# A change to a kernel

A Trainium2 kernel in raw Bass. Each change is traced through the code before it is run; then its result is given, and at the end why.

## The inputs

From the reference program:

~~~python
D_MODEL = 1024
BATCH = 1
SEQ = 512
DEPTH = 1
D_MIX = D_MODEL
D_A = D_MIX // 2
D_B = D_MIX - D_A
CHUNK = 128
H_A = 4
HD_A = D_A // H_A
H_B = 4
HD_B = D_B // H_B
CONV_W = 31
D_FF = 4 * D_MODEL
IN_COLS = 2 * D_A + 2 * D_B
EPS = 1e-6
HEAD_DIM = 64
DSA_HEADS = 8
DIFF_HEADS = 4
DIFF_DIM = 64
IDX_HEADS = 8
IDX_DIM = 64
TOPK_MAX = 256
D_FF_2 = 4 * D_MODEL
ROPE_THETA = 10000.0
Q_BLOCK = 128
NEG = -1e30
DSA_W = DSA_HEADS * HEAD_DIM
DIFF_W = DIFF_HEADS * 2 * DIFF_DIM
MIX_W = DSA_W + DIFF_W
IN_SIZES = (DSA_W, DSA_W, DSA_W,
            IDX_HEADS * IDX_DIM, IDX_DIM, IDX_HEADS,
            DIFF_W, DIFF_W, DIFF_W)
IN_COLS_2 = int(sum(IN_SIZES))
SPLIT_POINTS = tuple(int(v) for v in np.cumsum(IN_SIZES)[:-1])
f32 = jnp.float32
_drawn_inputs = setup_inputs
def setup_inputs(seed=0):
    out = dict(first_inputs(seed))
    for name, value in second_inputs(seed + 1).items():
        if name != "x":
            out[name + "_2"] = value
    return out
def setup_inputs(seed=0):
    import zlib
    import numpy as np
    out = dict(_drawn_inputs(seed))
    spreads = {}
    factors = {'sgu_ln_g': 9.54,
     'sgu_ln_b': 23.607,
     'conv_ln_b': 3.391,
     'g_post_mix_2': 3.989,
     'g_pre_mlp_2': 12.617,
     'g_post_mlp_2': 45.136,
     'g_diff_sub_2': 12.129,
     'lambda_q1_2': 43.528,
     'lambda_k1_2': 200.0,
     'lambda_q2_2': 2.781,
     'sgu_b': 3.059}
    for name, (base, spread) in spreads.items():
        noise = np.random.default_rng([zlib.crc32(name.encode()), seed]).standard_normal(out[name].shape)
        drawn = base * np.exp(spread * noise) if base else spread * noise
        out[name] = __import__('jax').numpy.asarray(drawn.astype(out[name].dtype))
    for name, factor in factors.items():
        out[name] = (out[name] * factor).astype(out[name].dtype)
    return out
~~~

## The kernel

This version passes the check below. Parts that the changes do not touch are left out, as marked.

~~~python
from contextlib import ExitStack
import math
import numpy as np
import concourse.bass as bass
from concourse import mybir
F32 = mybir.dt.float32
F32R = mybir.dt.float32r
ALU = mybir.AluOpType
ACT = mybir.ActivationFunctionType
P = 128
D = 1024
S = 512
KT = D // P
TB = S // P
FF = 4 * D
FT = FF // P
FH = FT // 2
# ... lines 18 to 43 left out
C_IDXK = C_FF1 + 4 * FH
C_QI = C_IDXK + 1
# ... lines 46 to 51 left out
C_FF2 = C_OUT2 + 8
# ... lines 53 to 55 left out
E_P2 = E_FF1 + 2 * FH
E_VD = E_P2 + 13
# ... lines 58 to 67 left out
PIECES = {19: 1, 20: 1, 21: 1, 27: 2, 30: 2, 31: 2, 32: 2}
# ... lines 69 to 79 left out
def pieces_at(n):
    if n < min(PIECES):
        return range(0)
    first = sum(PIECES.get(m, 3) for m in range(min(PIECES), n))
    return range(first, first + PIECES.get(n, 3))
# ... lines 85 to 89 left out
def rope_tokens(g):
    return LATER if g < 2 else slice(0, S)
# ... lines 92 to 100 left out
for _name, _n in (("norm1", 8), ("norm2", 8), ("final", 8), ("pre_mix", 8), ("post_mix", 8),
                  ("pre_mlp", 8), ("conv_b", 4), ("conv_g", 4), ("conv_lb", 4),
# ... lines 103 to 105 left out
NCOLS = _at
ROW_BS, ROW_LAM = 0, S
NROWS = S + 4 * HD
# ... lines 109 to 116 stand in the diff
def run_of(p):
    return next(run for run in range(len(PAIR_RUNS)) if p in pairs_of(run))
def place_in(p):
# ... lines 120 to 124 left out
def slot_of(p, role):
    first, _, count = PAIR_RUNS[run_of(p)]
    return (first + 2 * count + role) % SLOTS
def free_at(p, role):
    first = PAIR_RUNS[run_of(p)][0]
    return first - SLOTS + (slot_of(p, role) - first) % SLOTS + 1
def evacuations(f):
    return E_FF1 + f if f < 2 * FH else E_FF2 + f - 2 * FH
def square_bank(p):
    return 3 if p in (pairs_of(2)[-1], pairs_of(3)[-1]) else 5
def build(nc, a):
    ctx = ExitStack()
    with ctx:
# ... lines 138 to 146 left out
        def sem(name):
            return ctx.enter_context(nc.semaphore(name))
# ... lines 149 to 184 left out
        tmp = [sb(f"tmp{i}", [P, S]) for i in range(4)]
# ... lines 186 to 217 left out
        ropey = at("ropey", [P, 2, 2, S], F32, ul_at + 16384)
        probs4 = at("probs4", [P, 4, S], F32, ul_at + 24576)
        ym = at("ym", [P, KT, S], F32, uh_at + 8192)
        y0, y1 = x[:, 0:TB], x[:, TB:2 * TB]
        x4_rows = nc.dram_tensor("x4_rows", (TB, P, D), F32, kind="Internal").ap()
        post = at("post", [P, D], F32, behind + 8192)
# ... lines 224 to 236 left out
        cosr = at("cosr", [P, S], F32, behind + 10240)
        sinr = at("sinr", [P, S], F32, behind + 12288)
# ... lines 239 to 246 left out
        bank = [ctx.enter_context(nc.psum_tensor(f"bank{i}", [P, S], F32)) for i in range(8)]
# ... lines 248 to 265 left out
        high_ready, split_ready, chunk_done = sem("high_ready"), sem("split_ready"), sem("chunk_done")
# ... lines 267 to 269 left out
        sums_done, totals_ready, sd_ready, rn_ready, bc_done, bc_used = (
            sem("sums_done"), sem("totals_ready"), sem("sd_ready"), sem("rn_ready"), sem("bc_done"), sem("bc_used"))
        xh_ready, xl_ready, sq_ready, sq_added = sem("xh_ready"), sem("xl_ready"), sem("sq_ready"), sem("sq_added")
        x1_ready, part_done, conv_pool = sem("x1_ready"), sem("part_done"), sem("conv_pool")
        x1_kept, tap_ready, first_even_done = sem("x1_kept"), sem("tap_ready"), sem("first_even_done")
        evacuated, down_out = sem("evacuated"), sem("down_out")
# ... lines 276 to 288 left out
        scaled_part, t_made, t_rounded, t_ready = (
            sem("scaled_part"), sem("t_made"), sem("t_rounded"), sem("t_ready"))
        sum_made, sum_rounded, sum_ready = sem("sum_made"), sem("sum_rounded"), sem("sum_ready")
        product_done, product_kept, part_added = sem("product_done"), sem("product_kept"), sem("part_added")
        raised, row_scaled = sem("raised"), sem("row_scaled")
        natural_done, even_out_done = sem("natural_done"), sem("even_out_done")
# ... lines 295 to 300 stand in the diff
        logit_done, relu_out, score_step, top_step = (
            sem("logit_done"), sem("relu_out"), sem("score_step"), sem("top_step"))
# ... lines 303 to 313 left out
        first_squares, first_bias, first_gained, last_squares, last_root, last_factor, last_gained, first_scaled = (
            sem("first_squares"), sem("first_bias"), sem("first_gained"), sem("last_squares"), sem("last_root"),
            sem("last_factor"), sem("last_gained"), sem("first_scaled"))
# ... lines 317 to 324 left out
        def product_bank(p, i):
            return bank[(7 * place_in(p) + i + FIRST_BANK[run_of(p)]) % 5][:, EARLY]
# ... lines 327 to 332 left out
        def by_token(ap):
            return ap.rearrange("p (n half) -> p half n", half=2)
        def two(ap):
            return ap.rearrange("p (half n) -> p half n", half=2)
        def quarters(ap, i):
            return two(ap)[:, :, P * i:P * i + P]
        block = ctx.enter_context(nc.Block())
        @block.sync
        def _(sp):
            stream = a["wstream"]
            for k in range(KT):
                if k == 0:
                    sp.dma_start(raw[0][:, 0:512], stream[0][:, 0:512]).then_inc(half_loaded, 16)
                sp.dma_start(x[:, k], a["xT"][k]).then_inc(x_loaded[k], 16)
                if k == 3:
                    sp.dma_start(raw[0][:, 512:], stream[0][:, 512:]).then_inc(raw_loaded[0], 16)
            for c in (1, 2, 3):
                sp.dma_start(raw[c][:], stream[c]).then_inc(raw_loaded[c], 16)
            def load_rounds(first, last):
                with sp.Fori(first, last) as i:
                    for c in range(SLOTS):
                        sp.wait_ge(split_ready, i * SLOTS + (c - SLOTS + 1))
                        sp.dma_start(raw[c][:], stream[bass.ds(i * SLOTS + c, 1), :, :].rearrange("a p n -> (a p) n")
                                     ).then_inc(raw_loaded[c], 16)
            def load(n):
# ... lines 358 to 364 stand in the diff
                    for part in range(2):
                        p0 = 64 * (hh % 2) + 32 * part
                        sp.dma_start(dst[p0:p0 + 32, 2 * m + hh // 2], ropey[32 * hh:32 * hh + 32, g % 2, part]
                                     ).then_inc(rope_moved[g % 2], 16)
            moving = (C_OUT2 - 1) // SLOTS
            def load_range(first, last):
                middle = -(-first // SLOTS)
                for n in range(first, middle * SLOTS):
# ... lines 373 to 376 left out
            def load_behind_pairs(run):
                first, last = chunk_of(pairs_of(run)[0]), chunk_of(pairs_of(run)[-1]) + 2
                for n in range(first + SLOTS, last + SLOTS):
                    sp.wait_ge(sum_made, 4 * (pairs_of(run)[0] + (n - SLOTS - first) // 2 + 1))
# ... lines 381 to 383 left out
            load_range(C_FF1 + FH + SLOTS, C_FF1 + 2 * FH + SLOTS)
            load_behind_pairs(1)
            load_range(C_FF1 + 3 * FH + SLOTS, moving * SLOTS)
# ... lines 387 to 391 left out
            load_range((moving + 3) * SLOTS, C_FF2 + PLAIN + SLOTS)
# ... lines 393 to 396 left out
            def store(t, d):
                ds = slice(512 * d, 512 * d + 512)
                sp.dma_start(a["out"][t][:, ds], x4rows[:, t, ds]).then_inc(stored, 16)
            for t in range(TB):
                if t:
                    sp.wait_ge(pool_result, t)
                    store(t - 1, 0)
                sp.wait_ge(result, t + 1)
                store(t, 1)
            sp.wait_ge(result, TB + 1)
            store(TB - 1, 0)
            sp.wait_ge(stored, 16 * 2 * TB)
        @block.gpsimd
        def _(pool):
# ... lines 411 to 431 left out
            for i in range(4):
# ... lines 433 to 440 left out
                nc.gpsimd.tensor_tensor(wl[0][:, quarter], raw[0][:, quarter], wh[0][:, quarter].bitcast(F32),
                                        ALU.subtract).then_inc(half_split if i < 3 else split_ready, 1)
# ... lines 443 to 590 left out
        def _(pe):
# ... lines 592 to 837 left out
            def out1_last(o):
# ... lines 839 to 844 left out
                if o >= 4:
                    pe.wait_ge(xl_ready, KT + o - 3)
# ... lines 847 to 879 left out
            def feed_first(c0, e0, xl0, i, squares, between=None):
# ... lines 881 to 884 left out
                pe.wait_ge(xl_ready, xl0 + KT)
# ... lines 886 to 895 left out
            def pair(p):
                n, run = chunk_of(p), run_of(p)
                e = evacuations(tile_pair(p))
                alone = place_in(p) == 0
# ... lines 900 to 902 left out
                if alone:
                    pe.wait_ge(evacuated, e - 2)
                    if run == 3:
                        pe.wait_ge(down_out, 16 + TB + 1)
                else:
                    pe.wait_ge(part_added, 5 * p - 3)
                product(out[0], slot[0], 0, lambda k: xh[:, k, EARLY], lambda k: xl[:, k, EARLY]
                        ).then_inc(product_done, 1)
                if alone:
                    if run in (0, 2):
                        pe.wait_ge(t_ready, 16 if run else 6)
                    if run == 3:
                        pe.wait_ge(down_out, 16 + TB + 2)
                else:
                    pe.wait_ge(part_added, 5 * p - 2)
                product(out[1], slot[0], 1, lambda k: xh[:, 4 + k, EARLY], lambda k: xl[:, 4 + k, EARLY]
                        ).then_inc(product_done, 1)
                if run == 3 and alone:
# ... lines 921 to 926 stand in the diff
                else:
                    pe.wait_ge(part_added, 5 * p)
                product(out[2], slot[1], 1, lambda k: t_high[1][:, k], lambda k: t_low[1][:, k]
                        ).then_inc(product_done, 1)
                pe.wait_ge(sum_ready, 4 * p + 2)
                pe.wait_ge(evacuated, e if alone else e - 1)
                product(out[3], slot[1], 0, lambda k: t_high[0][:, k], lambda k: t_low[0][:, k]
# ... lines 934 to 941 stand in the diff
                        ).then_inc(product_done, 1)
                pe.wait_ge(sum_ready, 4 * p + 4)
# ... lines 944 to 947 left out
                pe.wait_ge(part_added, 5 * p + 1)
                product(out[6], slot[3], 0, lambda k: t_high[3][:, k], lambda k: t_low[3][:, k]
                        ).then_inc(chunk_done, 2)
            def spread_kept():
                pe.wait_ge(sum_ready, 4 * len(pairs_of(0)))
                norm_spread(5)
# ... lines 954 to 963 stand in the diff
                    pe.wait_ge(split_ready, dn0 + c + 1)
                    if kk == 0 and h:
                        pe.wait_ge(down_out, 8 * h + o - 1)
                    chunk_transposed((dn0 + c) % SLOTS, bank[4 + o][:], uh, ul, tiles0=8 * kk,
                                     operand=(ul_ready, h * FH + 8 * kk) if o == 0 else None,
                                     start=kk == 0, stop=kk == 1, hooks={0: spread_kept} if c == h == 0 else {})
                with pe.Fori(1, 4) as r:
                    for c in range(4):
                        o, kk = divmod(c, 2)
                        pe.wait_ge(split_ready, r * 4 + (dn0 + c + 1))
                        if kk == 0:
                            pe.wait_ge(down_out, r * 2 + (8 * h + o - 1))
# ... lines 976 to 980 left out
            def project(n, u, operand=None, hooks={}, tokens=slice(0, S)):
                pe.wait_ge(split_ready, n + 1)
                if n == C_QI + 3:
                    pe.wait_ge(down_out, 16)
                else:
                    pe.wait_ge(evacuated, E_P2 + u - 3)
                out = bank[5] if n == C_QI + 3 else bank[u % 4]
                chunk_transposed(n % SLOTS, out[:, tokens], xh, xl, operand=operand, hooks=hooks, tokens=tokens)
            def logits(i0):
                for i in range(i0, i0 + 4):
                    tb, h = 1 + i // HEADS, i % HEADS
                    N = (tb + 1) * P
                    if i in (0, 4):
                        pe.wait_ge(rope_moved[i // 4], 16 * 8)
                    if i == 0:
                        pe.wait_ge(ki_moved, 64)
                        pe.wait_ge(down_out, 16)
                        pe.wait_ge(wnat_ready, 1)
                        pe.wait_ge(evacuated, E_P2 + 5)
                        pe.wait_ge(bc_used, 8)
# ... lines 1001 to 1009 left out
            pe.wait_ge(bc_used, 7)
# ... lines 1011 to 1014 left out
            pe.wait_ge(evacuated, E_P2 + 1)
# ... lines 1016 to 1059 left out
            def values(n):
# ... lines 1061 to 1068 left out
                else:
# ... lines 1070 to 1072 left out
                    elif tb == 0:
                        pe.wait_ge(xl_ready, 3 * KT + 4 + h - 1)
# ... lines 1075 to 1085 left out
            def out2_part(o, k, slot, out):
                pe.wait_ge(xl_ready, 3 * KT + (k + 4) % 8 + 1)
                ws = slice(k % 4 * 256 + o % 2 * P, k % 4 * 256 + o % 2 * P + P)
                return three(out[:], wh[slot][:, ws], wl[slot][:, ws], xh[:, k], xl[:, k], k % 4 == 0, k % 4 == 3)
            def out2_piece(piece):
                o, k = divmod(piece, 4)
                n = C_OUT2 + o // 2
                if k == 0:
# ... lines 1094 to 1097 left out
                    if o == 1:
                        pe.wait_ge(xl_ready, 3 * KT + DIFF_HEADS)
# ... lines 1100 to 1114 left out
            def step(n):
                if n + 2 < TILES:
                    scores(n + 2)
                if n in SPREAD_AT and SPREAD_AT[n] < 2:
                    h = SPREAD_AT[n]
                    pe.wait_ge(bc_used, 8 + h)
# ... lines 1121 to 1129 left out
                if n in SPREAD_AT and SPREAD_AT[n] == 2:
                    pe.wait_ge(bc_used, 10)
                    norm_spread(10)
                if n in SPREAD_AT and SPREAD_AT[n] == 3:
                    pe.wait_ge(xl_ready, 3 * KT + 3)
# ... lines 1135 to 1141 left out
            def out2(m, ks):
                n = C_OUT2 + 4 + m
                pe.wait_ge(split_ready, n + 1)
                if m == 0 and ks[0] == 0:
                    pe.wait_ge(xl_ready, 3 * KT + 4 + 3)
# ... lines 1147 to 1162 left out
            norm_sums_last(12, 5 * KT)
            norm_spread(12)
            keep_warm(WARM_MIDDLE)
# ... lines 1166 to 1172 stand in the diff
                    pe.wait_ge(split_ready, n + 1)
                    if j == 0 and d == 1:
                        pe.wait_ge(evacuated, E_FF2 + (h + 1) * FH)
                    for t in order:
# ... lines 1177 to 1192 stand in the diff
                            mm(out, uh[:, f, ts], low, start=False, stop=False)
                            last = mm(out, ul[:, f, ts], high, start=False, stop=f == 15)
                        if j == 7 and t != order[-1]:
# ... lines 1196 to 1211 left out
            for h in range(2):
                if h == 0:
                    feed_first(C_FF2, E_FF2, 4 * KT, 13, 6 * KT)
                for p in pairs_of(2 + h):
                    pair(p)
                for d in range(2):
                    rows_group(C_FF2 + 2 * FH * h + FH + 8 * d, h, d)
        @block.scalar
        def _(act):
# ... lines 1221 to 1236 left out
            def norm_rb(i, out):
                act.wait_ge(bc_done, i + 1)
                A(out[:], NB[:], ACT.Copy).then_inc(bc_used, 1)
# ... lines 1240 to 1266 left out
            def sigmoid(j):
                act.wait_ge(evacuated, 2 * j + 2)
                A(tmb[j][:], tmp[j][:], ACT.Sigmoid).then_inc(sig_ready, 1)
            def head_in(h):
                act.wait_ge(centered, h + 1)
                if h >= 2:
                    act.wait_ge(bc_used, h)
# ... lines 1274 to 1276 left out
            def head_out(h):
                act.wait_ge(bc_used, h + 2)
# ... lines 1279 to 1287 left out
            def u_gelu(j):
                act.wait_ge(evacuated, E_U + j + 1)
                A(ug[:, j], tmp[j % 2][:], ACT.Gelu).then_inc(u_ready, 1)
# ... lines 1291 to 1361 left out
            for k in range(KT):
                act.wait_ge(x1_ready, k + 1)
                A(two(xh[:, k]), by_token(x1_bank[k % 4][:]), ACT.Copy, scale=col("norm2", k)).then_inc(xh_ready, 1)
                A(two(x[:, k]), by_token(x1_bank[k % 4][:]), ACT.Copy).then_inc(x1_kept, 1)
                act.wait_ge(x1_kept, k + 1)
                square(x[:, k])
            def scaled_parts(k, gain):
                if k % 4 >= 2:
                    act.wait_ge(t_ready, 2 * k - 2)
                for b, part, columns in zip(t_banks[k], (k % 4, 4 + k % 4), (EARLY, LATE)):
                    A(b[:, EARLY], x[:, part, columns], ACT.Copy, scale=col(gain, part)).then_inc(scaled_part, 1)
            def t_round(k):
                act.wait_ge(t_made, 4 * k + 4)
                for sides, b in zip(t_sides, t_banks[k]):
                    A(sides[:, :, 0, k % 4], two(b[:]), ACT.Copy).then_inc(t_rounded, 1)
# ... lines 1377 to 1385 left out
            def keep_product(p):
                act.wait_ge(product_done, 6 * p + 1)
                if place_in(p):
                    act.wait_ge(part_added, 5 * p - 3)
                A(two(first_product(p)), by_token(product_bank(p, 0)), ACT.Copy).then_inc(product_kept, 1)
            def raise_tile(p, i):
                f = tile_pair(p) + i
                act.wait_ge(evacuated, evacuations(f) + 1)
                A(pair_buffer(p, i), pair_buffer(p, i), ACT.Relu).then_inc(raised, 1)
                act.wait_ge(raised, 2 * p + i + 1)
                A(uh[:, f % FH], pair_buffer(p, i), ACT.Square).then_inc(uh_ready, 1)
# ... lines 1397 to 1400 left out
            def plain_tiles(c0, first, norm, k0, p, gain):
                def evacuate(c):
                    act.wait_ge(chunk_done, c0 + c + 1)
                    act.wait_ge(ul_ready, first + c - 1) if c >= 2 else act.wait_ge(sq_added, 6 * KT if first else 2 * KT)
                    A(two(sq[c % 2][:]), by_token(bank[c % 4][:]), ACT.Relu).then_inc(evacuated, 1)
                def squared(c):
# ... lines 1407 to 1416 stand in the diff
                t_round(k0)
                evacuate(0)
                t_round(k0 + 1)
                scaled_parts(k0 + 2, gain)
                squared(0)
                evacuate(1)
                scaled_parts(k0 + 3, gain)
                t_round(k0 + 2)
                squared(1)
                evacuate(2)
                t_round(k0 + 3)
# ... lines 1428 to 1439 left out
            def pair_tiles(run):
                keep_product(pairs_of(run)[0])
                for p in pairs_of(run):
# ... lines 1443 to 1452 left out
            act.wait_ge(xl_ready, KT + 6)
# ... lines 1454 to 1458 left out
            act.wait_ge(down_out, 8)
            pair_tiles(1)
            act.wait_ge(chunk_done, C_FF1 + 3 * FH)
            act.dma_start(cosr[:], a["cos"]).then_inc(tables_loaded, 16)
            act.dma_start(sinr[:], a["sin"]).then_inc(tables_loaded, 16)
            act.wait_ge(gain_ready, 1)
            for k in range(KT):
                act.wait_ge(down_out, 8 + k + 1)
# ... lines 1467 to 1473 left out
            A(nlam[:, 2:4], nlam[:, 0:2], ACT.Exp).then_inc(lam_exp, 1)
            act.wait_ge(tables_scaled, 2)
# ... lines 1476 to 1482 stand in the diff
                        p0 = 64 * (hh % 2) + 32 * part
                        act.dma_start(dst[p0:p0 + 32, 2 * m + hh // 2, cs], ropey[32 * hh:32 * hh + 32, g % 2, part, cs]
                                      ).then_inc(rope_moved[g % 2], 16)
            act.wait_ge(ki_ready, 1)
# ... lines 1487 to 1540 left out
                    act.wait_ge(turned, turns_to(n - 1) + e + 1)
                    A(pT[n % 2][e][:, 0:N], bank[turn_bank[e]][:, 0:N], ACT.Copy).then_inc(pT_ready, 1)
            def keep_output(h):
# ... lines 1544 to 1550 stand in the diff
                act.wait_ge(o_kept, h + 1)
                A(sq[h % 2][:], kept[h][:], ACT.Square).then_inc(head_sq, 1)
            def head_roots(n):
                act.wait_ge(sums_done, n // 8 * 2 + 7)
                A(sd[:, 0:8], NB[:, 0:8], ACT.Sqrt).then_inc(sd_ready, 1)
            def head_high(h):
                act.wait_ge(chunk_done, C_OUT2)
                act.wait_ge(bc_used, 9 + h)
                A(xh[:, 4 + h], kept[h][:] if h < 2 else NB[:], ACT.Copy).then_inc(xh_ready, 1)
            def step(n):
# ... lines 1561 to 1571 left out
                for piece in pieces_at(n):
                    o, k = divmod(piece, 4)
                    if k == 3:
# ... lines 1575 to 1578 left out
                        A(two(ym[:, o]), by_token(bank[(2, 7)[o % 2]][:]), ACT.Copy).then_inc(evacuated, 1)
# ... lines 1580 to 1605 left out
            def keep_x4(k):
                act.wait_ge(xl_ready, 4 * KT + k + 1)
# ... lines 1608 to 1613 left out
            for k in range(KT):
                if k == 0:
                    act.wait_ge(x4_begun, 1)
                    A(quarters(xh[:, 0], 0), quarters(x4_bank[0][:], 0), ACT.Copy, scale=col("pre_mlp", 0)).then_inc(x4_half_high, 1)
                    act.wait_ge(x4_ready, 1)
                    A(quarters(xh[:, 0], 1), quarters(bank[3][:], 1), ACT.Copy, scale=col("pre_mlp", 0)).then_inc(xh_ready, 1)
# ... lines 1620 to 1625 stand in the diff
                    square(x[:, k - 1])
# ... lines 1627 to 1634 stand in the diff
                act.wait_ge(x4_turned, k + 1)
                for b in range(4):
                    act.dma_start(x4_rows.rearrange("t (c j) d -> j (t c) d", j=32)[:, :, k * P + 32 * b:k * P + 32 * b + 32],
# ... lines 1638 to 1641 left out
            act.wait_ge(chunk_done, C_FF2 + 2 * FH)
            pair_tiles(3)
            act.wait_ge(chunk_done, C_FF2 + 3 * FH)
            act.dma_start(post[:], a["post"].partition_broadcast(P)).then_inc(post_loaded, 16)
            for i in range(4):
                act.wait_ge(x4_saved[i], 16 * KT)
# ... lines 1648 to 1655 stand in the diff
                A(tmb[t][:], y1[:, t], ACT.Square, scale=row_scale[:, t:t + 1],
                  accum_out=row_squares[:, 4 + t:5 + t]).then_inc(last_squares, 1)
                act.wait_ge(last_squares, t + 1)
# ... lines 1659 to 1671 left out
        def _(dve):
            V = nc.vector
            chain = [0]
            def link(ins):
                chain[0] += 1
                ins.then_inc(dve_chain, 1)
                dve.wait_ge(dve_chain, chain[0])
            def mul(out, p, q):
                return V.tensor_tensor(out, p, q, ALU.mult)
# ... lines 1681 to 1691 left out
            def low_part(k, src, gain):
                dve.wait_ge(xh_ready, lows[0] + 1)
                V.scalar_tensor_tensor(out=two(xl[:, k]), in0=src, scalar=gain, in1=two(xh[:, k].bitcast(F32)),
                                       op0=ALU.mult, op1=ALU.subtract).then_inc(xl_ready, 1)
                lows[0] += 1
            def low_of(k, src):
                dve.wait_ge(xh_ready, lows[0] + 1)
                V.tensor_tensor(xl[:, k], src, xh[:, k].bitcast(F32), ALU.subtract).then_inc(xl_ready, 1)
                lows[0] += 1
            def lam_products():
                link(mul(tmp[0][:, 0:HD], rows[:, ROW_LAM:ROW_LAM + HD], rows[:, ROW_LAM + HD:ROW_LAM + 2 * HD]))
                V.reduce_sum(nlam[:, 0:1], tmp[0][:, 0:HD], mybir.AxisListType.X).then_inc(lam_dots, 1)
                link(mul(tmp[1][:, 0:HD], rows[:, ROW_LAM + 2 * HD:ROW_LAM + 3 * HD], rows[:, ROW_LAM + 3 * HD:]))
                V.reduce_sum(nlam[:, 1:2], tmp[1][:, 0:HD], mybir.AxisListType.X).then_inc(lam_dots, 1)
# ... lines 1706 to 1718 left out
            V.memset(tmp[0][:], 0.0).then_inc(zeros_ready, 1)
# ... lines 1720 to 1734 left out
            dve.wait_ge(bc_used, 1)
            def value(j):
                dve.wait_ge(chunk_done, C_GLU + 2 * j + 1)
                mul(two(gpad[:, j, PAD:]), by_token(bank[(2 * j) % 4][:]), two(rb[:])).then_inc(evacuated, 1)
            def gate(j):
                dve.wait_ge(chunk_done, C_GLU + 2 * j + 2)
                mul(two(tmp[j][:]), by_token(bank[(2 * j + 1) % 4][:]), two(rb[:])).then_inc(evacuated, 1)
            def glu(j):
                dve.wait_ge(sig_ready, j + 1)
                mul(gpad[:, j, PAD:], gpad[:, j, PAD:], tmb[j][:]).then_inc(glu_ready, 1)
            steps = [0]
            def conv(taps):
                for i in range(steps[0], steps[0] + taps):
# ... lines 1748 to 1763 left out
                    else:
                        out = (conv_o if t % 2 else conv_a)[:, j % 2] if t >= TAPS - 2 else acc
                        ins = V.scalar_tensor_tensor(out=out, in0=src, scalar=w, in1=acc, op0=ALU.mult, op1=ALU.add)
# ... lines 1767 to 1940 left out
            def t_sums(k, part, gain):
                first, second = x[:, k % 4], x[:, 4 + k % 4]
# ... lines 1943 to 2026 left out
            def scaled_down(k, n0, done0):
# ... lines 2028 to 2030 left out
                V.tensor_tensor(two(x[:, k]), down, two(x[:, k]), ALU.add).then_inc(down_out, 1)
            def plain_run(c0, norm, k0, p, gain):
# ... lines 2033 to 2047 left out
                dve.wait_ge(t_ready, 2 * k0 + 8)
# ... lines 2049 to 2085 left out
            dve.wait_ge(bc_used, 6)
            link(mul(rb[:], rb[:], rb[:]))
            second = pairs_of(1)[0]
# ... lines 2089 to 2099 left out
            mul(fgp[:], col("final", 0, 8), col("pre_mix", 0, 8)).then_inc(gain_ready, 1)
            dve.wait_ge(gain_ready, 1)
            for k in range(KT):
                scaled_down(k, C_FF1 + 3 * FH, 8)
                low_part(k, two(x[:, k]), fgp[:, k:k + 1])
                if k == 0:
                    dve.wait_ge(uh_ready, 2 * FH)
# ... lines 2107 to 2113 left out
            link(V.reciprocal(rn[:, 0:4], sd[:, 0:4]))
            link(mul(stats[:, 0, 0:4], rn[:, 0:4], NB[:, 4:8]))
            mul(rn[:, 4:8], stats[:, 0, 0:4], rn[:, 0:4]).then_inc(second_mean, 1)
            dve.wait_ge(sd_ready, 8)
            link(V.reciprocal(stats[:, 1, 0:4], sd[:, 4:8]))
            mul(rn1[:], stats[:, 1, 0:4], rn[:, 0:4]).then_inc(rn_ready, 2)
            dve.wait_ge(bc_done, 7)
            dve.wait_ge(tables_loaded, 32)
            mul(cosr[:], cosr[:], NB[:]).then_inc(tables_scaled, 1)
            mul(sinr[:], sinr[:], NB[:]).then_inc(tables_scaled, 1)
# ... lines 2124 to 2127 left out
            link(mul(two(tmp[0][0:32, :]), by_token(b0[0:32, :]), two(cosr[0:32, :])))
            link(mul(two(tmp[1][0:32, :]), by_token(b0[32:64, :]), two(sinr[0:32, :])))
            link(V.tensor_tensor(tmb[0][0:32, :], tmp[0][0:32, :], tmp[1][0:32, :], ALU.subtract))
            link(mul(two(tmp[0][0:32, :]), by_token(b0[32:64, :]), two(cosr[0:32, :])))
            link(mul(two(tmp[1][0:32, :]), by_token(b0[0:32, :]), two(sinr[0:32, :])))
            V.tensor_tensor(tmb[1][0:32, :], tmp[0][0:32, :], tmp[1][0:32, :], ALU.add).then_inc(ki_ready, 1)
            dve.wait_ge(bc_used, 7)
            V.scalar_tensor_tensor(out=two(tmp[3][64:96, :]), in0=by_token(b0[64:96, :]), scalar=IDX_SCALE, in1=two(rb[64:96, :]),
# ... lines 2136 to 2145 stand in the diff
            def rope_second(g, n, second):
                dve.wait_ge(chunk_done, n + 2)
                cs = rope_tokens(g)
                mul(two(tmp[1][:, cs]), by_token(second[:, cs]), two(sinr[:, cs])).then_inc(rope_step, 1)
                mul(two(tmp[2][:, cs]), by_token(second[:, cs]), two(cosr[:, cs])).then_inc(evacuated, 1)
# ... lines 2151 to 2171 stand in the diff
                    N = (tb + 1) * P
                    dve.wait_ge(relu_out, i + 1)
                    w = wnat[:, tb, h:h + 1]
# ... lines 2175 to 2177 left out
                    else:
                        dve.wait_ge(score_step, i)
                        ins = V.scalar_tensor_tensor(out=work[:, tb, 0:N], in0=relus[i % 4][:, 0:N], scalar=w,
                                                     in1=work[:, tb, 0:N], op0=ALU.mult, op1=ALU.add)
                    ins.then_inc(score_step, 1)
                    if h == HEADS - 1:
                        dve.wait_ge(score_step, i + 1)
                        link(V.tensor_tensor(work[:, tb, N - P:N], work[:, tb, N - P:N], mask[:, S - P:], ALU.add))
# ... lines 2186 to 2206 left out
            def x3_scale(k):
                if k == 0:
                    dve.wait_ge(bc_used, 8)
# ... lines 2210 to 2271 left out
            def head_low(h):
                if h == 2:
                    dve.wait_ge(xl_ready, 3 * KT + 2)
                    lows[0] += 2
                dve.wait_ge(xh_ready, lows[0] + 1)
                V.tensor_tensor(xl[:, 4 + h], NB[:], xh[:, 4 + h].bitcast(F32), ALU.subtract).then_inc(xl_ready, 1)
                lows[0] += 1
            def step(n):
# ... lines 2280 to 2302 left out
                if n in SPREAD_AT:
                    h = SPREAD_AT[n]
                    dve.wait_ge(bc_done, 9 + h)
                    V.scalar_tensor_tensor(out=kept[h][:] if h < 2 else NB[:], in0=kept[h][:], scalar=diff_gain[:],
                                           in1=NB[:], op0=ALU.mult, op1=ALU.mult).then_inc(bc_used, 1)
# ... lines 2308 to 2334 left out
            for k in range(KT):
# ... lines 2336 to 2339 left out
                if k < KT - 1:
                    V.tensor_tensor(two(ym[:, k]), by_token(bank[OUT2_BANKS[k % 4]][:]), two(ym[:, k]), ALU.add).then_inc(evacuated, 1)
# ... lines 2342 to 2352 left out
            def x4_first():
# ... lines 2354 to 2356 left out
                mul(early, quarters(ym[:, 0], 0), quarters(NB[:], 0)).then_inc(y_scaled, 1)
                mul(late, quarters(ym[:, 0], 1), quarters(NB[:], 1)).then_inc(y_scaled, 1)
# ... lines 2359 to 2363 left out
            def x4_scale(k):
# ... lines 2365 to 2367 left out
                mul(x4_bank[k % 3][:], ym[:, k], NB[:]).then_inc(y_scaled if k < KT - 1 else bc_used, 1)
            def x4_sum(k):
# ... lines 2370 to 2373 left out
                else:
                    dve.wait_ge(bc_used, 13)
                V.tensor_tensor(out, out, x[:, k], ALU.add).then_inc(x4_ready, 1)
            def x4_low(k):
# ... lines 2378 to 2380 left out
                for i, (wait, src, signal) in enumerate(((x4_half_high, x4_bank[0], x4_half_low),
                                                         (xh_ready, bank[3], xl_ready))):
                    dve.wait_ge(wait, lows[0] + 1 if i else 1)
                    V.scalar_tensor_tensor(out=quarters(xl[:, 0], i), in0=quarters(src[:], i), scalar=col("pre_mlp", 0),
                                           in1=quarters(xh[:, 0].bitcast(F32), i), op0=ALU.mult, op1=ALU.subtract
                                           ).then_inc(signal, 1)
# ... lines 2387 to 2397 left out
            plain_run(C_FF2, 13, 4, pairs_of(2)[0], "pre_mlp")
            pair_run(2)
            dve.wait_ge(rn_ready, 14)
            link(mul(row_scale[:], rn[:, 0:TB], rn[:, 0:TB]))
            link(mul(row_weight[:], row_scale[:], row_scale[:]))
            link(V.reciprocal(row_weight[:], row_weight[:]))
            V.tensor_scalar(row_weight_mean[:], row_weight[:], 1.0 / D, None, ALU.mult).then_inc(row_scaled, 1)
            def rows_out(n0, done0, i):
                if i < 3:
                    dve.wait_ge(rows_done, done0 + i + 1)
                else:
                    dve.wait_ge(chunk_done, n0 + 8)
            for k in range(KT):
                if k >= 4:
                    dve.wait_ge(x4_saved[k % 4], 64)
# ... lines 2413 to 2420 stand in the diff
            weight_sums_first(first)
            weight_rest(first, 0)
            weight_rest(first, 1)
            weight_sums_last(first)
            weight_rest(first, 2)
            weight_rest(first, 3)
            for i, t in enumerate(ROW_ORDER[1]):
                rows_out(C_FF2 + FH + 8, 3, i)
                V.tensor_copy(y1[:, t], bank[t][:]).then_inc(down_out, 1)
# ... lines 2430 to 2438 stand in the diff
            link(V.tensor_scalar(row_bias[:], row_squares[:, 0:TB], 1.0 / D, EPS, ALU.mult, ALU.add))
# ... lines 2440 to 2452 stand in the diff
                V.scalar_tensor_tensor(out=x4rows[:, t, 512:], in0=bank[t][:], scalar=row_factor[:, t:t + 1],
                                       in1=x4rows[:, t, 512:], op0=ALU.mult, op1=ALU.add).then_inc(result, 1)
# ... lines 2455 to 2529 left out
~~~

## The check

Each version is built for the chip and then run in the instruction-level simulator with its race detector on. The run must end, and the outputs must be finite and agree with the reference within bounds. A version can fail by a data race, a semaphore race, a deadlock, NaN or inf, wrong values, a read of memory that it has not written, or a refusal by the build. The simulator fills memory that was never written with NaN and refuses most reads of bytes that still belong to an earlier tile. The race detector takes semaphore waits and drains, with what follows from them, as order. Queue order serves between TensorE's matmuls and transposes, except in the row-tile case below; on another engine it does not order a compute instruction's write after an earlier compute instruction's read, whatever the distance. It also counts as data races, when nothing orders them, two engines on one PSUM bank and 32-partition quadrant, reads included; two matmuls from different row tiles of one tiling mode into one bank and quadrant; and two Pool instructions in which different Q7 cores both read or both write the same 16 partitions, the cores being counted from each operand's start partition. A wait on an engine's compute instruction covers its earlier compute instructions. Most reads of SBUF or PSUM bytes last written under another tensor's name are refused, padding included.

## Change 1, to the kernel above

~~~diff
--- before.py
+++ after.py
@@ -109,8 +109,8 @@
 PAIR_RUNS = ((C_FF1 + PLAIN, PLAIN, FH // 2 - PLAIN // 2), (C_FF1 + 2 * FH, FH, FH // 2),
              (C_FF2 + PLAIN, 2 * FH + PLAIN, FH // 2 - PLAIN // 2),
              (C_FF2 + 2 * FH, 3 * FH, FH // 2))
-FIRST_BANK = (3, 0, 3, 1)
-ROW_ORDER = ((0, 1, 2, 3), (1, 2, 3, 0))
+FIRST_BANK = (3, 2, 3, 1)
+ROW_ORDER = ((0, 1, 2, 3), (1, 2, 3, 0), (2, 3, 1, 0))
 def pairs_of(run):
     first = sum(count for _, _, count in PAIR_RUNS[:run])
     return range(first, first + PAIR_RUNS[run][2])
@@ -295,6 +295,7 @@
         gain_ready, second_mean, lam_dots, x3_ready = (
             sem("gain_ready"), sem("second_mean"), sem("lam_dots"), sem("x3_ready"))
         tables_scaled, rope_step, rope_ready = sem("tables_scaled"), sem("rope_step"), sem("rope_ready")
+        first_rope, second_rope = sem("first_rope"), sem("second_rope")
         rope_moved = [sem("rope_moved_even"), sem("rope_moved_odd")]
         ki_ready, ki_moved, wi_transposed, wnat_ready = (
             sem("ki_ready"), sem("ki_moved"), sem("wi_transposed"), sem("wnat_ready"))
@@ -358,7 +359,7 @@
                 sp.wait_ge(split_ready, n - SLOTS + 1)
                 sp.dma_start(raw[n % SLOTS][:], stream[n]).then_inc(raw_loaded[n % SLOTS], 16)
             def move_rope(g, dst, m):
-                sp.wait_ge(rope_ready, g + 1)
+                sp.wait_ge(rope_ready, g - 5)
                 if g == 7:
                     sp.wait_ge(logit_done, 24)
                 for hh in range(4):
@@ -921,6 +922,8 @@
                     pe.wait_ge(down_out, 16 + TB + 3)
                 if alone and run in (0, 2):
                     pe.wait_ge(t_ready, 16 if run else 8)
+                if alone and run == 1:
+                    pe.wait_ge(down_out, 8)
                 pe.wait_ge(sum_ready, 4 * p + 1)
                 if alone:
                     pe.wait_ge(evacuated, e - 1)
@@ -934,8 +937,6 @@
                         ).then_inc(product_done, 1)
                 pe.wait_ge(sum_ready, 4 * p + 3)
                 pe.wait_ge(evacuated, e)
-                if alone and run == 1:
-                    pe.wait_ge(down_out, 8)
                 if alone and run == 3:
                     pe.wait_ge(down_out, 16 + TB + 4)
                 product(out[4], slot[2], 0, lambda k: t_high[2][:, k], lambda k: t_low[2][:, k]
@@ -954,10 +955,7 @@
             def feed_forward(h, c0):
                 for p in pairs_of(h):
                     pair(p)
-                if h == 0:
-                    pe.wait_ge(part_added, 5 * p + 3)
-                else:
-                    pe.wait_ge(evacuated, evacuations(2 * FH - 1))
+                pe.wait_ge(part_added, 5 * p + 3)
                 dn0 = c0 + 2 * FH * h + FH
                 for c in range(4):
                     o, kk = divmod(c, 2)
@@ -1166,7 +1164,7 @@
             def rows_group(n0, h, d):
                 tail = 6 if h and d else 8
                 last_pair = pairs_of(2 + h)[-1]
-                order = ROW_ORDER[h < d]
+                order = ROW_ORDER[2 if d == 0 else 1 - h]
                 for j in range(tail):
                     n = n0 + j
                     s = n % SLOTS
@@ -1177,16 +1175,16 @@
                         ts = slice(t * P, t * P + P)
                         out = bank[t if d else 4 + t][:]
                         if j == d == 0:
-                            if t == 0:
-                                pe.wait_ge(part_added, 5 * last_pair + 3 + 2 * h)
+                            if t >= 2:
+                                pe.wait_ge(sum_ready, 4 * last_pair + 4)
                             elif t == 1:
                                 pe.wait_ge(ul_ready, tile_pair(last_pair))
                             else:
-                                pe.wait_ge(sum_ready, 4 * last_pair + 4)
+                                pe.wait_ge(part_added, 5 * last_pair + 3 + 2 * h)
                         for kk in range(2):
                             f = 2 * j + kk
                             ws = slice(kk * 512, kk * 512 + 512)
-                            if d == 0 and t == 0:
+                            if d == 0 and t == order[0]:
                                 pe.wait_ge(ul_ready, 2 * FH + h * FH + f + 1)
                             high, low = wh[s][:, ws], wl[s][:, ws]
                             mm(out, uh[:, f, ts], high, start=f == 0, stop=False)
@@ -1407,10 +1405,10 @@
                     act.wait_ge(evacuated, evacuations(first + c) + 1)
                     A(uh[:, c], sq[c % 2][:], ACT.Square).then_inc(uh_ready, 1)
                     A(sq[c % 2][:], sq[c % 2][:], ACT.Square).then_inc(square_ready, 1)
-                scaled_parts(k0, gain)
                 if first:
                     act.wait_ge(xl_ready, 5 * KT)
                 else:
+                    scaled_parts(k0, gain)
                     act.wait_ge(xl_ready, 2 * KT)
                     act.wait_ge(sq_added, 2 * KT)
                 scaled_parts(k0 + 1, gain)
@@ -1476,7 +1474,7 @@
             norm_rb(6, rb)
             norm_rb(7, rb2)
             def move_rope(g, dst, m):
-                act.wait_ge(rope_ready, g + 1)
+                act.wait_ge(evacuated, E_P2 + 1 + 2 * g + 2)
                 cs = rope_tokens(g)
                 for hh in range(4):
                     for part in range(2):
@@ -1544,7 +1542,7 @@
                 act.wait_ge(pv_done, 4 * (h + 1))
                 if h == 0:
                     act.wait_ge(ki_moved, 64)
-                    act.wait_ge(rope_ready, 6)
+                    act.wait_ge(evacuated, E_VD)
                 if h >= 2:
                     act.wait_ge(sums_done, 6 + h)
                 A(kept[h][:], bank[1 if h == 3 else 6][:], ACT.Copy).then_inc(o_kept, 1)
@@ -1620,6 +1618,10 @@
                 else:
                     act.wait_ge(x4_ready, k + 1)
                     A(xh[:, k], x4_bank[k % 3][:], ACT.Copy, scale=col("pre_mlp", k)).then_inc(xh_ready, 1)
+                if k == KT - 1:
+                    act.wait_ge(xl_ready, 4 * KT + 6)
+                    act.wait_ge(bc_used, 13)
+                    scaled_parts(4, "pre_mlp")
                 if k:
                     keep_x4(k - 1)
                     act.wait_ge(x4_kept, k)
@@ -1627,8 +1629,6 @@
             keep_x4(KT - 1)
             act.wait_ge(x4_kept, KT)
             square(x[:, KT - 1])
-            act.wait_ge(xl_ready, 4 * KT + 6)
-            act.wait_ge(bc_used, 13)
             plain_tiles(C_FF2, 2 * FH, 13, 4, pairs_of(2)[0], "pre_mlp")
             pair_tiles(2)
             for k in range(KT):
@@ -1648,8 +1648,8 @@
             for t in range(TB):
                 act.dma_start(x4rows[:, t], x4_rows[t]).then_inc(x4_moved, 16)
             act.wait_ge(row_scaled, 1)
-            for t in range(TB):
-                act.wait_ge(down_out, 16 + 2 * TB + t + 1)
+            for i, t in enumerate(ROW_ORDER[2]):
+                act.wait_ge(down_out, 16 + 2 * TB + i + 1)
                 A(tmp[t][:], y0[:, t], ACT.Square, scale=row_scale[:, t:t + 1], accum_out=row_squares[:, t:t + 1]).then_inc(first_squares, 1)
             def last_rows(t):
                 act.wait_ge(last_added, t + 1)
@@ -2136,10 +2136,10 @@
                                    op0=ALU.mult, op1=ALU.mult).then_inc(evacuated, 1)
             def rope_first(g, n, first):
                 dve.wait_ge(chunk_done, n + 1)
-                if g:
-                    dve.wait_ge(rope_ready, g)
-                else:
-                    dve.wait_ge(ki_ready, 1)
+                if g > 6:
+                    dve.wait_ge(rope_ready, g - 6)
+                else:
+                    dve.wait_ge(evacuated, E_VD)
                 cs = rope_tokens(g)
                 mul(two(tmp[0][:, cs]), by_token(first[:, cs]), two(cosr[:, cs])).then_inc(rope_step, 1)
                 mul(two(tmb[3][:, cs]), by_token(first[:, cs]), two(sinr[:, cs])).then_inc(evacuated, 1)
@@ -2151,21 +2151,42 @@
             def rope_even(g):
                 if g >= 2:
                     dve.wait_ge(rope_moved[g % 2], 128 * (g // 2))
-                dve.wait_ge(rope_step, 3 * g + 2)
+                dve.wait_ge(rope_step, 3 * (g - 6) + 2)
                 cs = rope_tokens(g)
                 V.tensor_tensor(ropey[:, g % 2, 0, cs], tmp[0][:, cs], tmp[1][:, cs], ALU.subtract).then_inc(rope_step, 1)
             def rope_odd(g, out0):
                 cs = rope_tokens(g)
                 dve.wait_ge(evacuated, out0 + 2)
-                dve.wait_ge(rope_step, 3 * g + 3)
+                dve.wait_ge(rope_step, 3 * (g - 6) + 3)
                 V.tensor_tensor(ropey[:, g % 2, 1, cs], tmp[2][:, cs], tmb[3][:, cs], ALU.add).then_inc(rope_ready, 1)
             def rope_join(g, out0):
                 rope_even(g)
                 rope_odd(g, out0)
             def early_rope(g):
-                rope_first(g, C_QI + 2 * g, bank[(2 * g + 1) % 4])
-                rope_second(g, C_QI + 2 * g, bank[5 if g == 1 else (2 * g + 2) % 4])
-                rope_join(g, E_P2 + 1 + 2 * g)
+                n, out0 = C_QI + 2 * g, E_P2 + 1 + 2 * g
+                cs = rope_tokens(g)
+                first = by_token(bank[(2 * g + 1) % 4][:, cs])
+                second = by_token(bank[5 if g == 1 else (2 * g + 2) % 4][:, cs])
+                cosines, sines = two(cosr[:, cs]), two(sinr[:, cs])
+                dve.wait_ge(chunk_done, n + 1)
+                if g:
+                    dve.wait_ge(evacuated, out0)
+                else:
+                    dve.wait_ge(ki_ready, 1)
+                mul(two(tmp[0][:, cs]), first, cosines).then_inc(first_rope, 1)
+                dve.wait_ge(first_rope, 2 * g + 1)
+                mul(first, first, sines).then_inc(first_rope, 1)
+                dve.wait_ge(chunk_done, n + 2)
+                mul(two(tmp[2][:, cs]), second, cosines).then_inc(second_rope, 1)
+                dve.wait_ge(second_rope, 2 * g + 1)
+                mul(second, second, sines).then_inc(second_rope, 1)
+                if g >= 2:
+                    dve.wait_ge(rope_moved[g % 2], 128 * (g // 2))
+                dve.wait_ge(first_rope, 2 * g + 2)
+                V.tensor_tensor(two(ropey[:, g % 2, 1, cs]), two(tmp[2][:, cs]), first, ALU.add).then_inc(evacuated, 1)
+                dve.wait_ge(second_rope, 2 * g + 2)
+                V.tensor_tensor(two(ropey[:, g % 2, 0, cs]), two(tmp[0][:, cs]), second, ALU.subtract
+                                ).then_inc(evacuated, 1)
             def index_scores(i0):
                 for i in range(i0, i0 + 4):
                     tb, h = 1 + i // HEADS, i % HEADS
@@ -2413,8 +2434,8 @@
                 V.transpose(x4_stage[k % 4][:].rearrange("p (t c j) -> p t c j", t=TB, c=4),
                             x[:, k].rearrange("p (t c j) -> p t c j", t=TB, c=4)).then_inc(x4_turned, 1)
             dve.wait_ge(x4_turned, KT)
-            for t in range(TB):
-                rows_out(C_FF2 + FH, 0, t)
+            for i, t in enumerate(ROW_ORDER[2]):
+                rows_out(C_FF2 + FH, 0, i)
                 V.tensor_copy(y0[:, t], bank[4 + t][:]).then_inc(down_out, 1)
             first = pairs_of(3)[0]
             dve.wait_ge(down_out, 16 + TB)
@@ -2430,9 +2451,9 @@
             for i in range(4):
                 dve.wait_ge(x4_saved[i], 16 * KT)
             pair_run(3)
-            for t in range(TB):
-                rows_out(C_FF2 + 3 * FH, 6, t)
-                dve.wait_ge(down_out, 16 + TB + t + 1)
+            for i, t in enumerate(ROW_ORDER[2]):
+                rows_out(C_FF2 + 3 * FH, 6, i)
+                dve.wait_ge(down_out, 16 + TB)
                 V.tensor_tensor(y0[:, t], bank[4 + t][:], y0[:, t], ALU.add).then_inc(down_out, 1)
             dve.wait_ge(post_loaded, 16)
             dve.wait_ge(first_squares, TB)
@@ -2440,13 +2461,15 @@
             mul(row_bias[:], row_bias[:], row_weight[:]).then_inc(first_bias, 1)
             for t in range(TB):
                 mul(y0[:, t], y0[:, t], post[:, 0:512]).then_inc(first_gained, 1)
+            dve.wait_ge(down_out, 16 + 3 * TB)
+            link(V.tensor_copy(bank[4][:], post[:, 512:]))
             dve.wait_ge(x4_moved, 16 * TB)
             def last_add(t):
                 dve.wait_ge(rows_done, 9 + t + 1)
                 V.tensor_tensor(y1[:, t], bank[t][:], y1[:, t], ALU.add).then_inc(last_added, 1)
             def last_gain(t):
                 dve.wait_ge(last_added, t + 1)
-                mul(bank[t][:], y1[:, t], post[:, 512:]).then_inc(last_gained, 1)
+                mul(bank[t][:], y1[:, t], bank[4][:]).then_inc(last_gained, 1)
             def row_result(t):
                 dve.wait_ge(last_gained, t + 1)
                 dve.wait_ge(last_factor, t + 1)
~~~

### Trace

1. Hunks in the diff's order.
- `FIRST_BANK[1]` 0→2: run 1's product banks. `ROW_ORDER` gains (2,3,1,0).
- New semaphores `first_rope`, `second_rope`.
- SP `move_rope` waits `rope_ready` g-5.
- PE `pair`: for run 1's first pair, `down_out` 8 moves from before `out[4]` to before `out[2]`.
- `feed_forward`: one wait, `part_added` 5p+3, for both halves.
- `rows_group`: d=0 order, waits keyed by t (banks 4..7), `ul_ready` on `order[0]`.
- `plain_tiles` and the x4 loop: `scaled_parts(4)` moves into k=7, with its two waits.
- ACT `move_rope` and `keep_output` wait on `evacuated`; first-square loop follows the new order.
- DVE: rope waits rebased, `early_rope` rewritten in place in PSUM.
- DVE: y0 copies and adds in the new order; bank 4 receives `post[:, 512:]`, read by `last_gain`.

2. Run 1 banks. `(7 * place_in(p) + i + FIRST_BANK) % 5` at place 0 gives 2,3,4,0,1,2,3 for i=0..6. Only bank 4 overlaps the down projection (`bank[4 + o]`, o=0,1). `out[2]` is bank 4, and the moved `pe.wait_ge(down_out, 8)` stands before it. The wait for `out[0]` is only `evacuated` e-2; is bank 2 free? It held run 0 products whose last tiles that count omits. PE has by then run the first half's down projection, whose `operand=(ul_ready, ...)` follows the tiles as they are read, and a low part exists only after its tile's evacuation. Banks 2, 3, 0 and 1 are free.

3. Can the earlier `down_out` 8 close a cycle? It counts DVE reads of down chunks PE has already issued, and ACT also waits on 8 before `pair_tiles(1)`, so nothing DVE needs from `pair_tiles(1)` can precede it. No cycle.

4. End of run 1. `FIRST_BANK` 2 at place 7 starts at 51%5=1: banks 1,2,3,4,0,1,2, so bank 4 is `out[3]`. From the steady waits, the next pair's `out[1]` takes the bank of this pair's `out[3]` after `part_added, 5 * p - 2`, which is 5(p-1)+3. So 5p+3 frees bank 4, as the new wait asks. With the old start (bank 4 first) bank 4 was also `out[5]`, which needed the evacuation; that is gone. Bank 5 (`square_bank`) is next written at c=2, after c=1 has needed the half's remaining tiles through `ul_ready`. Closed for both banks.

5. Early rope, values. tmp0=first·cos, first becomes first·sin, tmp2=second·cos, second becomes second·sin. Odd is tmp2+first, even is tmp0-second, as in the old formula. Views match: `by_token` on the sliced bank against `two` on sliced SBUF, for `LATER` as well. Each instruction has at most one PSUM tensor input and writes fp32, as the Trainium skill's PSUM page requires.

6. Early rope, ordering. Same-engine DVE hazards need waits. For g=0: `first_rope` 1 before overwriting `first`, 2 before the odd add; `second_rope` 1 before overwriting `second`, 2 before the subtract. For g=5: 11 and 12 on each. `tmp[0]` reuse waits `evacuated` out0=E_P2+1+2g, both increments of g-1; g=0 uses `ki_ready`, whose signalling add reads `tmp[0]` last. The odd add's read of `tmp[2]` is covered since `second_rope` 2g+1 was waited on. `ropey[g%2]` is written only after `rope_moved` 128·(g//2): g=4 needs 256, two moves of 8·16. Closed.

7. Does `evacuated` still free the right bank? `project` u waits E_P2+u-3, the evacuation of u-4, except u=4, which waits `down_out` 16 and uses bank 5. The first increment of g is the last access of u=2g+1, and reaches E_P2+2g+2; the second closes u=2g+2. At u=5 the wait is E_P2+2, the first increment of g=0. The first increment now also needs chunk n+2; PE's u=2g+2 waits E_P2+2g-1 (for g=1 `down_out` 16), already given by g-2 or earlier, so no loop. For g=1, bank 5 ends at E_P2+5, the count `logits` waits for.

8. Late ropes. E_VD=E_P2+13 is 1+2·6, so six early ropes end there. g=6: steps 1 and 2, even waits 2, odd waits 3, `rope_ready` becomes 1. g=7 waits `rope_ready` 1; steps 4 and 5, even waits 5, odd 6. SP waits 1 and 2. ACT's g waits E_P2+3+2g, both halves of `ropey`. The callers' g ranges are left out; E_VD and `keep_output`'s old `rope_ready, 6` fit a split at six. `keep_output`'s E_VD still follows every early read.

9. `scaled_parts(4)` at k=7 reads `x[:, 0]` and `x[:, 4]`. Their `keep_x4` ran at k=1 and k=5, and `x4_kept` 6 was waited on at k=6. Could its banks still hold x4 tiles 6 or 7? `t_banks` is left out. The accompanying `xl_ready` 4·KT+6 and `bc_used` 13 are the conditions for a bank of tile 5 (`x4_bank[2]`) and NB, while `scaled_parts(5)` still waits 5·KT. Both moved waits are met by then: `keep_x4(5)` needed the first, `x4_ready` 8 the second through `x4_sum(7)`. No cycle; the printed lines show no conflict, and `scaled_part` increments keep their order.

10. Rows, d=0. Order 2,3,1,0 uses banks 6,7,5,4. t≥2 waits `sum_ready`, t=1 `ul_ready`, t=0 `part_added`: the same condition per bank as before. Bank 4 for h=0 is `out[3]` (+3); for h=1, start 50%5=0, it is `out[4]` (+5). Both agree with `3 + 2 * h`. Low parts are waited on at t=2, first in each j. For d=1, `1-h` gives ROW_ORDER[1] at h=0 and [0] at h=1, equal to the old `h < d`.

11. DVE reads banks 6,7,5,4 with `rows_out` index i; `rows_done` 1..3 and then chunk n0+8 match PE's order. The second pass waits 16+TB, covering all y0 copies. ACT waits 24+i+1 with t in the same order and accumulates into column t, so results land where they did.

12. Bank 4 as a copy of `post`. `post_loaded` 16 precedes it; `down_out` 16+3·TB covers DVE's last read of bank 4 and `rows_out` the last PE write. PE's remaining group writes `bank[t]`, t=0..3. `link` orders the copy before `last_gain`, which has one PSUM input. Part of PE's tail is left out, but the group's printed `out` stays off bank 4.

13. Forecast: no fault follows from the printed lines. The riskiest new access is the in-place PSUM product of `early_rope` under a matmul reusing that bank; it is closed by `evacuated` now being raised on the last read of each bank, which `project` waits for. What remains open is the unseen `t_banks` and rope callers.

Verdict before the run: it passes the check (chance of passing: 86 in 100).

### Result

The version passed the check. It also gave the right result on a Trainium2 chip.

## Why change 1 passed

A near version failed with a data race:

~~~text
PsumBankConflict: PSUM bank conflict (core 0): Activation WRITE(bank6) and the earlier DVE READ(bank6) both use PSUM bank 6, partitions 0-31, and nothing orders them: the earlier instruction is DVE instruction #1043 and engine Activation is only synchronized with DVE instructions through #1039.
[cut]
~~~

From that version to this one:

~~~diff
--- before.py
+++ after.py
@@ -1406,8 +1406,8 @@
                     A(uh[:, c], sq[c % 2][:], ACT.Square).then_inc(uh_ready, 1)
                     A(sq[c % 2][:], sq[c % 2][:], ACT.Square).then_inc(square_ready, 1)
-                scaled_parts(k0, gain)
                 if first:
                     act.wait_ge(xl_ready, 5 * KT)
                 else:
+                    scaled_parts(k0, gain)
                     act.wait_ge(xl_ready, 2 * KT)
                     act.wait_ge(sq_added, 2 * KT)
@@ -1630,6 +1630,4 @@
             act.wait_ge(x4_kept, KT)
             square(x[:, KT - 1])
-            act.wait_ge(xl_ready, 4 * KT + 6)
-            act.wait_ge(bc_used, 13)
             plain_tiles(C_FF2, 2 * FH, 13, 4, pairs_of(2)[0], "pre_mlp")
             pair_tiles(2)
~~~

The easiest place to break was the move of `scaled_parts(4, "pre_mlp")` into the x4 loop at `k == KT - 1`. `plain_tiles` began with its own `scaled_parts(k0, gain)`; here that call stands under `else` of `if first:`, so the later run (`first` = `2 * FH`, k0 = 4) does not repeat it, while the early run (`first` = 0) keeps it.

The near version kept the call for both runs, so ACT wrote the tiles of `t_banks[4]` twice. The second write came after DVE could start on the first pair of `scaled_part` increments. `scaled_parts` waits for `t_ready` only when `k % 4 >= 2`; for k = 4 nothing held it back. Its waits on `xl_ready` and `bc_used` were already met and covered no such read.

The message has an ACT write and an earlier DVE read of bank 6 unordered. The read is likely one in `t_sums`: `keep_x4(KT - 1)` had already waited for `xl_ready` `4 * KT + 8`, which covers the last low part. `t_banks` and most of `t_sums` are left out.

The rule, from the check and the Trainium skill's PSUM page: two engines on one bank and quadrant need an order. Calling once supplies it. The second hunk removes only satisfied waits.

The trace in hindsight. Step 9 decided the tested place, in part: its counts hold (`x4_kept` 6 at k = 6, `keep_x4(5)` needing 4·KT+6), but it never said that the `else` makes the call happen once, which the near version shows to be the point. Step 9 rested on the left-out `t_banks` and on an unseen condition in `x4_sum`; step 10's "is `out[3]` (+3)" for h=0 on the unprinted PLAIN; step 8 on the unseen callers; step 2 on unseen low-part code. The pass settles these doubts for the simulator, and the correct chip result is reported as well.

To carry over. When a call that writes PSUM is moved earlier out of a shared helper, check that the helper skips it for that caller and keeps it for others; a repeated write can meet a reader that the first write's signal already released.
